# A change to a kernel

A Trainium2 kernel in Tile. Each change is traced through the code before it is run; then its result is given, and at the end why.

## The inputs

From the reference program:

~~~python
D_MODEL = 1024
BATCH = 1
SEQ = 512
DEPTH = 1
GRID_W = 64
CTX_LEN = 256
H_RET = 4
RET_DK = 128
RET_DV = 128
RET_W = H_RET * RET_DV
H_GDN = 4
GDN_DK = 128
GDN_DV = 128
GDN_W = H_GDN * GDN_DV
SHORT_CONV = 3
CHUNK = 128
ROPE_BASE = 10000.0
N_STATE = 2 * RET_W + 2 * GDN_W + 4 * H_GDN
N_QUERY = 2 * RET_W + 2 * GDN_W + 2 * D_MODEL
N_IN = N_STATE + N_QUERY
N_EXPERTS = 64
TOP_K = 8
N_GROUPS = 8
TOPK_GROUPS = 4
D_EXPERT = 256
D_SHARED = 256
ROUTED_SCALE = 2.5
EXPERT_BLOCK = 128
EPS = 1e-6
D_MIX = D_MODEL
CONV_CH = D_MIX // 2
CONV_WIDTH = 31
N_HEADS = 8
HEAD_DIM = (D_MIX - CONV_CH) // N_HEADS
ATTN_W = N_HEADS * HEAD_DIM
NA_ROWS = 8
NA_COLS = 16
QB_W = 16
KB_W = 32
N_EXPERTS_2 = 16
D_EXPERT_2 = 2048
EC_FACTOR = 2
N_MOD = 6
NEG_INF = -1e30
W_IN_COLS = 2 * CONV_CH + 3 * ATTN_W
_drawn_inputs = setup_inputs
def setup_inputs(seed=0):
    out = dict(first_inputs(seed))
    for name, value in second_inputs(seed + 1).items():
        if name != "x":
            out[name + "_2"] = value
    return out
def setup_inputs(seed=0):
    import zlib
    import numpy as np
    out = dict(_drawn_inputs(seed))
    spreads = {}
    factors = {'norm_mix_post': 3.65,
     'norm_ffn_post': 5.486,
     'ret_gn_w': 4.362,
     'gdn_norm_w': 4.1,
     'ctx_2': 3.268,
     'b_mod_2': 4.5,
     'norm_mix_g_2': 8.0,
     'conv_b_2': 8.0,
     'conv_ln_g_2': 8.0,
     'conv_ln_b_2': 8.0,
     'rpb_2': 8.0,
     'norm_ffn_g_2': 8.0}
    for name, (base, spread) in spreads.items():
        noise = np.random.default_rng([zlib.crc32(name.encode()), seed]).standard_normal(out[name].shape)
        drawn = base * np.exp(spread * noise) if base else spread * noise
        out[name] = jnp.asarray(drawn.astype(out[name].dtype))
    for name, factor in factors.items():
        out[name] = (out[name] * factor).astype(out[name].dtype)
    return out
~~~

## The kernel

This version passes the check below. Parts that the changes do not touch are left out, as marked.

~~~python
import itertools
from contextlib import ExitStack
from types import SimpleNamespace
import numpy as np
import concourse.bass as bass
import concourse.tile as tile
from concourse import mybir
from concourse._compat import with_exitstack
F32 = mybir.dt.float32
F32R = mybir.dt.float32r
BF = mybir.dt.bfloat16
I32 = mybir.dt.int32
U32 = mybir.dt.uint32
AF = mybir.ActivationFunctionType
OP = mybir.AluOpType
AX = mybir.AxisListType
PSUM = bass.MemoryType.PSUM
DRAM = bass.MemoryType.DRAM
P = 128
D = 1024
ND = 8
NX = 512
NC_ = 256
NT = 768
EPS = 1e-6
DK = 128
RSQ_DK = DK ** -0.5
C_ID, C_UI, C_LI, C_US, C_LS, C_ONE, C_IOTA = range(7)
N_SQ = 7
O_POS = N_SQ * 128
O_NM = O_POS + 8
O_LS8 = O_NM + 4 * 32
O_TOK = O_LS8 + 64
O_END = O_TOK + 4
O_COS, O_SIN, O_DF, O_DB = 0, 4 * 64, 4 * 64 + 4 * 128, 4 * 64 + 5 * 128
# ... lines 36 to 73 left out
    kept = np.concatenate([sq.transpose(1, 0, 2).reshape(128, N_SQ * 128), pos, nm.reshape(128, 128), ls8, tok], axis=1)
    first = np.concatenate([cos, sin, np.maximum(f - p, 0), np.maximum(p - f, 0)], axis=1)
    return kept.astype(np.float32), first.astype(np.float32)
R_C, R_CC, R_GMIX, R_GFFN, R_CONV, R_RGN, R_GGN = 0, 8, 16, 24, 32, 68, 72
R_C2, R_CC2, R_GMIX2, R_GFFN2, R_CB2, R_LNG, R_LNB = 76, 84, 92, 100, 108, 112, 116
NE, FE, CAP, XB = 64, 256, 128, 32
NE2, FE2, CAP2 = 16, 2048, 64
BIG = float(1 << 20)
NW = 4
TAPS = 16
CLASSES = (("z", 64, 12), ("s", 128, 24), ("u1", 256, 8), ("u2", 512, 12), ("u4", 1024, 30))
class K:
    def __init__(self, ctx, tc, a, out, dbg, stop):
        self.ctx, self.tc, self.a, self.out, self.dbg, self.stop = ctx, tc, a, out, dbg or {}, stop
        self.nc = tc.nc
        self.cp = ctx.enter_context(tc.tile_pool(name="cp", bufs=1))
        self.wp = ctx.enter_context(tc.tile_pool(name="wp", bufs=NW))
        self.up = ctx.enter_context(tc.tile_pool(name="up", bufs=1))
        self.pp = ctx.enter_context(tc.tile_pool(name="pp", bufs=8, space=PSUM))
        self.dp = ctx.enter_context(tc.tile_pool(name="dp", bufs=1, space=DRAM))
        self.uid = 0
        self.chains = []
    def nm(self, s):
        self.uid += 1
        return f"{s}_{self.uid}"
    @staticmethod
    def shaped(v, shape):
        if len(shape) == 2:
            return v.rearrange("p (a b) -> p a b", a=shape[0])
        if len(shape) == 3:
            return v.rearrange("p (a b c) -> p a b c", a=shape[0], b=shape[1])
        if len(shape) == 4:
            return v.rearrange("p (a b c d) -> p a b c d", a=shape[0], b=shape[1], c=shape[2])
        return v
    def ps(self, *shape):
        t = self.pp.tile([P, 512], F32, tag="b", name=self.nm("ps"))
        if not shape:
            return t
        return self.shaped(t[:, :int(np.prod(shape))], shape)
    def u(self, *shape, dt=F32, parts=P, name="u"):
        n = int(np.prod(shape))
        words = (n + 1) // 2 if dt == BF else n
        for tag, size, bufs in CLASSES:
            if words <= size:
                break
        else:
            raise ValueError(shape)
        t = self.up.tile([P, size * (2 if dt == BF else 1)], dt, tag=tag, bufs=bufs, name=self.nm(name))
        return self.shaped(t[:parts, :n], shape)
    def wload(self, src):
        t = self.wp.tile([P, 2048], F32, tag="w", name=self.nm("w"))
        n = int(np.prod(src.shape[1:]))
        v = self.shaped(t[:, :n], tuple(src.shape[1:]))
        self.nc.sync.dma_start(v, src)
        return v
    def wrows(self, name, r0, n):
        return self.wload(self.a[name][r0:r0 + n * P].rearrange("(k p) f -> p k f", p=P))
    def wcols(self, name, c0, n):
        return self.wload(self.a[name][:, c0:c0 + n].rearrange("(k p) f -> p k f", p=P))
    def dump(self, name, ap, *idx):
        if name in self.dbg:
            d = self.dbg[name]
            self.nc.sync.dma_start(d[idx] if idx else d, ap)
    def rsqrt(self, x, n, name="rs"):
        nc = self.nc
        y, si, t = self.u(n, name=name), self.u(n, dt=I32, name="rqi"), self.u(n, name="rqu")
        nc.vector.tensor_scalar(si, x.bitcast(I32), 1, None, op0=OP.logical_shift_right)
        nc.vector.tensor_scalar(y.bitcast(I32), si, -1.0, float(0x5F3759DF), op0=OP.mult, op1=OP.add)
        nc.vector.tensor_mul(t, y, y)
        nc.vector.scalar_tensor_tensor(t, t, -0.5, x, op0=OP.mult, op1=OP.mult)
        nc.vector.scalar_tensor_tensor(y, t, 1.5, y, op0=OP.add, op1=OP.mult)
        nc.vector.tensor_mul(t, y, y)
        nc.vector.tensor_mul(t, t, x)
        c = self.u(n, name="rqc")
        nc.vector.tensor_scalar(c, t, 0.375, -1.25, op0=OP.mult, op1=OP.add)
        nc.vector.tensor_mul(c, c, t)
        nc.vector.scalar_tensor_tensor(y, c, 1.875, y, op0=OP.add, op1=OP.mult)
        return y
    def split(self, x, shape, lo=None, name="sp"):
        hi, low = self.u(*shape, dt=F32R, name=name + "h"), self.u(*shape, dt=F32R, name=name + "l")
        self.nc.scalar.copy(hi, x)
        (lo or self.nc.vector).tensor_sub(low, x, hi.bitcast(F32))
        return hi, low
    @staticmethod
    def three(l, r):
        n = range(len(l))
        return [(l[k][i], r[k][j]) for i, j in ((0, 0), (1, 0), (0, 1)) for k in n]
    def acc_mm(self, ps, pairs):
        n = len(pairs)
        for i, (l, r) in enumerate(pairs):
            self.nc.tensor.matmul(ps, l, r, start=(i == 0), stop=(i == n - 1))
    def transposes(self, ps, srcs, parts=P):
        for i, s in enumerate(srcs):
            self.nc.tensor.transpose(ps[:, i], s, self.ident[:parts, :parts])
    def start(self, *gens):
        self.chains += gens
    def tick(self):
        for g in list(self.chains):
            if next(g, self) is self:
                self.chains.remove(g)
    def drain(self):
        while self.chains:
            self.tick()
    def dense(self, ps, pairs, every=2):
        n = len(pairs)
        for i, (l, r) in enumerate(pairs):
            self.nc.tensor.matmul(ps, l, r, start=(i == 0), stop=(i == n - 1))
            if i % every == every - 1:
                self.tick()
    def paced(self, ps, pairs, every):
        n = len(pairs)
        for i, (l, r) in enumerate(pairs):
            self.nc.tensor.matmul(ps, l, r, start=(i == 0), stop=(i == n - 1))
            if i % every == every - 1:
                self.tick()
                yield
    def setup(self):
# ... lines 191 to 193 left out
        self.cst = cp.tile([P, O_END], F32, name="cst")
# ... lines 195 to 200 left out
        self.col = cp.tile([P, P], F32, name="col")
        nc.vector.tensor_copy(self.col, pt[:, 0])
        bc = cp.tile([P, 24], F32, name="bc24")
        nc.scalar.dma_start(bc, a["heads"].rearrange("(o f) -> o f", o=1).to_broadcast([P, 24]))
        self.lg, self.alog, self.dtb = bc[:, 0:8], bc[:, 8:16], bc[:, 16:24]
    def silu_cols(self, r0, tag):
        nc = self.nc
        cm = self.u(ND, 32, name="cm" + tag)
        nc.gpsimd.memset(cm, 0.0)
        src = self.col[:, r0:r0 + 16]
        e = self.u(16, name="sce")
        nc.scalar.activation(e, src, AF.Exp, scale=-1.0)
        nc.vector.tensor_scalar(e, e, 1.0, None, op0=OP.add)
        nc.vector.reciprocal(e, e)
        nc.vector.tensor_mul(cm[:, :, 0:2], src.rearrange("p (r k) -> p k r", r=2),
                             e.rearrange("p (r k) -> p k r", r=2))
        return cm
    def mod_part(self, w, b, cm, mcol, bk, pause):
        nc = self.nc
        brow = self.u(512, name="brow")
# ... lines 221 to 225 left out
        ps = self.ps()
# ... lines 227 to 243 left out
    def bcast_row(self, cols, name):
        nc = self.nc
        dst = self.u(D, name=name)
        for h in range(2):
            ps = self.ps(4, P)
            for k in range(4):
                dg = self.u(P, name="dg")
                nc.vector.tensor_scalar(dg, self.ident, cols[:, 4 * h + k:4 * h + k + 1], None, op0=OP.mult)
                nc.tensor.matmul(ps[:, k], self.ones, dg, start=True, stop=True)
            nc.scalar.copy(dst[:, h * 512:(h + 1) * 512], ps.rearrange("p a b -> p (a b)"))
        return dst
    def load_bcast(self, name):
        t = self.u(D, name=name)
        self.nc.scalar.dma_start(t, self.a[name].to_broadcast([P, D]))
        return t
    def rms_stats(self, tiles):
        nc, n = self.nc, len(tiles)
        ss = self.u(n, name="ss")
        for t, x in enumerate(tiles):
            junk = self.u(D, name="junk")
            nc.scalar.activation(junk, x, AF.Square, accum_out=ss[:, t:t + 1])
        nc.vector.tensor_scalar(ss, ss, 1.0 / D, EPS, op0=OP.mult, op1=OP.add)
        return self.rsqrt(ss, n)
    def mod_cols(self, gcol, mcol, which_sc, r, tag):
        A = self.cp.tile([P, ND], F32, name="A" + tag)
        self.nc.vector.scalar_tensor_tensor(A, mcol[:, which_sc * 8:which_sc * 8 + 8, r], 1.0, gcol,
                                            op0=OP.add, op1=OP.mult)
        return A
    def normed_T(self, tiles, A, B, name, perm=False):
        return self.feat_T(self.normed(tiles), A, B, name, perm)
    def normed(self, tiles):
        nc = self.nc
        rs = self.rms_stats(tiles)
        xs = []
        for t, x in enumerate(tiles):
            y = self.u(D, name="xs")
            nc.vector.tensor_scalar(y, x, rs[:, t:t + 1], None, op0=OP.mult)
            xs.append(y)
        return xs
    def split_T(self, tiles, per, A, B, name):
        nc, out = self.nc, []
        n = 1024 // per
        for i, big in enumerate(tiles):
            hi, lo = self.u(per, n, dt=F32R, name=name + "h"), self.u(per, n, dt=F32R, name=name + "l")
            for j in range(per):
                k = per * i + j
                nc.scalar.activation(hi[:, j], big[:, j], AF.Identity, scale=A[:, k:k + 1], bias=B[:, k:k + 1])
                nc.vector.tensor_scalar(big[:, j], big[:, j], A[:, k:k + 1], B[:, k:k + 1], op0=OP.mult, op1=OP.add)
            nc.vector.tensor_sub(lo, big, hi.bitcast(F32))
            out += [(hi[:, j], lo[:, j]) for j in range(per)]
        return out
    def feat_T(self, xs, A, B, name, perm=False):
        nc, n = self.nc, len(xs)
        per = 1024 // (n * P)
        views, big = [], None
        for k in range(ND):
            if k % per == 0:
                big = self.u(per, n * P, name=name)
            pt = self.ps(n, P)
            self.transposes(pt, [x[:, k * P:(k + 1) * P] for x in xs])
            dst, src = big[:, k % per], pt.rearrange("p t f -> p (t f)")
            if perm:
                src = src.rearrange("p (r m c) -> p r m c", m=8, c=8)
                dst = dst.rearrange("p (m r c) -> p r m c", m=8, c=8)
            nc.vector.tensor_scalar(dst, src, A[:, k:k + 1], B[:, k:k + 1], op0=OP.mult, op1=OP.add)
            views.append(big[:, k % per])
        return views
    def phase_a(self):
# ... lines 312 to 321 left out
        mcol = self.mcol = cp.tile([P, 48, 2], F32, name="mcol1")
        hc, hx = [], []
        self.start(self.rows_T(ct, hc, "hc"), self.rows_T(xt, hx, "hx"))
        for _ in self.mod_part("w_mod", "b_mod", cm, mcol, 0, 3):
            self.tick()
        self.drain()
        for n in range(2):
            for _ in self.w_split(n, 0):
                pass
        gm = self.col[:, R_GMIX:R_GMIX + 8]
        Ax = self.mod_cols(gm, mcol, 1, 0, "x1")
        Ac = self.mod_cols(gm, mcol, 1, 1, "c1")
        self.hx = self.split_T(hx, 2, Ax, mcol[:, 0:8, 0], "hx")
        self.hc = self.split_T(hc, 4, Ac, mcol[:, 0:8, 1], "hc")
        del hx, hc
        self.ghalf = cp.tile([P, 8], F32, name="ghalf")
        nc.vector.tensor_scalar(self.ghalf, self.col[:, R_RGN:R_RGN + 8], 0.5, None, op0=OP.mult)
        self.yT = [[None, None], [None, None]]
        self.gsp = self.dp.tile([16, P, NX], F32, name="gsp")
        self.start(self.later_mods(cm))
        self.gates_ab()
        gs = [SimpleNamespace(p=p, k=0, v=0, q=0, z=[]) for p in range(2)]
        for g in gs:
# ... lines 345 to 355 left out
    def later_mods(self, cm):
        nc = self.nc
        yield from self.ret_consts()
        for bk in (1, 2):
            yield from self.mod_part("w_mod", "b_mod", cm, self.mcol, bk, 2)
        cm2 = self.silu_cols(R_C2, "2")
        mcol = self.mcol2 = self.cp.tile([P, 48, 2], F32, name="mcol2")
        for bk in range(3):
            yield from self.mod_part("w_mod_2", "b_mod_2", cm2, mcol, bk, 2)
    def w_stream(self, name, tiles, ahead):
        self.w_name, self.w_tiles, self.w_raw, self.w_ready, self.w_ahead = name, tiles, {}, {}, ahead
        self.w_groups = [(i, j) for i, (_, m) in enumerate(tiles) for j in {"a": (0,), "c": (0, 1), "r": (2,)}[m]]
        self.w_at = 0
    def w_in1(self):
        tiles = [(2048, "a")]
        for p in range(2):
            tiles += [(c + 256 * p, "c") for c in (1024, 1536, 3088)]
            tiles += [(4112 + 1024 * b + 256 * (2 * p + i), "c") for i in range(2) for b in range(2)]
            tiles += [(3600 + 256 * p, "c")]
        for p in range(2):
            tiles += [(c + 256 * p, "r") for c in (0, 512, 2064)] + [(2576 + 256 * p, "c")]
        self.w_stream("w_in", tiles, 1)
    def w_fetch(self, i):
        if i < len(self.w_tiles) and i not in self.w_raw:
            c, m = self.w_tiles[i]
            if m == "a":
                self.w_raw[i] = self.u(ND, P, name="wa")
                self.nc.sync.dma_start(self.w_raw[i], self.a[self.w_name][:, c:c + P].rearrange("(k p) f -> p k f", p=P))
            else:
                self.w_raw[i] = self.wcols(self.w_name, c, 256)
    def w_split(self, n, wait):
        for _ in range(wait):
            yield
        if n < len(self.w_groups) and n not in self.w_ready:
            i, j = self.w_groups[n]
            self.w_fetch(i)
            w, res = self.w_raw[i], self.w_ready.setdefault(n, [])
            for h in (range(2) if j == 2 else (0,)):
                src = w[:, 4 * h:4 * h + 4] if j == 2 else w[:, :, j * P:(j + 1) * P]
                res.append(self.split(src, (4, 256) if j == 2 else (ND, P), self.nc.gpsimd, "ws"))
                yield
    def w_next(self):
        n = self.w_at
        self.w_at += 1
        for _ in self.w_split(n, 0):
            pass
        for i in range(self.w_ahead):
            self.w_fetch(self.w_groups[n][0] + 1 + i)
        self.start(self.w_split(n + 1, 2))
        return self.w_ready.pop(n)
    def feat(self, w, j, x, n):
        ps = self.ps()[:, :n]
        self.dense(ps, [(w[:, k, j * P:(j + 1) * P], x[k]) for k in range(ND)], 2 if n == NX else 4)
        return ps
    def feat3(self, w, x, n):
        ps = self.ps()[:, :n]
        self.dense(ps, self.three([(w[0][:, k], w[1][:, k]) for k in range(ND)], x), 6 if n == NX else 12)
        return ps
    def gates_ab(self):
        nc = self.nc
        w = self.w_next()[0]
        sb = self.u(NT, parts=16, name="abT")
        for off, n, x in ((0, NX, self.hx), (NX, NC_, self.hc)):
            nc.scalar.copy(sb[:, off:off + n], self.feat3(w, x, n)[:16])
        self.la = None
        self.start(self.gate_cols(sb))
    def gate_cols(self, sb):
# ... lines 423 to 427 left out
        new = lambda n: cp.tile([P, 6, 8], F32, name=n)
        z, t1 = self.u(6, 8), self.u(6, 8)
        be, la, g, gl, eg, egl, et, neg = [new(n) for n in ("be", "la", "g", "gl", "eg", "egl", "et", "neg")]
# ... lines 431 to 433 left out
        nc.vector.tensor_scalar(be, be, 1.0, None, op0=OP.add)
# ... lines 435 to 463 left out
    def gdn_feats(self, g):
# ... lines 465 to 479 left out
        for j in range(2):
            self.start(self.gdn_q(g, j, self.feat3(self.w_next()[0], self.hx, NX)))
    def conv_silu(self, parts, ct):
        nc = self.nc
        taps = [self.col[:, R_CONV + 12 * i + ct:][:, :1] for i in range(3)]
        ts = []
        for ps, n in parts:
# ... lines 487 to 493 left out
        for t, (_, n) in zip(ts, parts):
# ... lines 495 to 502 left out
        return ts
    def to_rows(self, ts, dsts, scale=1.0):
        pts = []
        for t, d in zip(ts, dsts):
            n = d.shape[1]
            pt = self.ps(n, P)
            self.transposes(pt, [t[:, i * P:(i + 1) * P] for i in range(n)])
            pts.append(pt)
        yield
        for pt, d in zip(pts, dsts):
            self.nc.scalar.activation(d, pt, AF.Copy, scale=scale)
# ... lines 514 to 534 left out
    def to_cols(self, srcs, dsts):
        pts = []
        for s in srcs:
            pt = self.ps(s.shape[1], P)
            self.transposes(pt, [s[:, i] for i in range(s.shape[1])])
            pts.append(pt)
        yield
        for pt, d in zip(pts, dsts):
            self.nc.scalar.copy(d, pt.rearrange("p a b -> p (a b)"))
        yield
    def gdn_k(self, g, j, px, pc):
        ts = yield from self.conv_silu([(px, NX), (pc, NC_)], 4 + 2 * g.p + j)
        ks = [g.Kx[:, j], g.Kc[:, j]]
        yield from self.to_rows(ts, ks)
        yield from self.unit_rows(ks, 1.0)
        yield from self.to_cols(ks, [g.kTx[:, j], g.kTc[:, j]])
        while self.la is None:
            yield
        yield from self.gdn_decay(g, j)
        g.k += 1
    def gdn_v(self, g, j, px, pc):
        ts = yield from self.conv_silu([(px, NX), (pc, NC_)], 8 + 2 * g.p + j)
        yield from self.to_rows(ts, [g.Vx[:, j], g.Vc[:, j]], 0.5)
        g.v += 1
    def gdn_q(self, g, j, px):
        nc = self.nc
        ts = yield from self.conv_silu([(px, NX)], 2 * g.p + j)
# ... lines 562 to 653 left out
    def gdn_scan(self, g):
# ... lines 655 to 659 left out
        def weigh(step):
            for h in range(2):
                n = order[1][step]
                Vw[h, step] = self.u(P, name="vw")
                nc.gpsimd.tensor_scalar(Vw[h, step], g.Vt(h, n), self.beta[:, n, 4 + 2 * p + h:][:, :1], None, op0=OP.mult)
        weigh(0)
        yield
        for step in range(6):
# ... lines 668 to 671 left out
            V = {(d, h): Vw.pop((h, step)) if d else g.Vt(h, n_(0)) for d, h in ch}
# ... lines 673 to 683 left out
            for i, (d, h) in enumerate(ch):
                n = n_(d)
                R = g.Rx[d][:, 4 * h + n] if n < 4 else g.Rc[d][:, 2 * h + n - 4]
# ... lines 687 to 729 left out
    def out_gate(self, g):
        nc = self.nc
        gz = self.u(2, NX, name="gz")
        for j in range(2):
            ps = self.feat3(self.w_next()[0], self.hx, NX)
            nc.scalar.activation(gz[:, j], ps, AF.Tanh, scale=0.5)
            nc.vector.scalar_tensor_tensor(gz[:, j], gz[:, j], 1.0, ps, op0=OP.add, op1=OP.mult)
            g.z.append(gz[:, j])
    def gated(self, g, on, br, c0):
        nc = self.nc
        while len(g.z) < 2:
            yield
        self.yT[br][g.p] = self.u(2, NX, name="yT")
        for j in range(2):
            pt = self.ps(4, P)
            self.transposes(pt, [on[:, j * 4 + n] for n in range(4)])
            yield
            nc.vector.scalar_tensor_tensor(self.yT[br][g.p][:, j], pt.rearrange("p a b -> p (a b)"),
                                           self.ghalf[:, c0 + 2 * g.p + j:][:, :1], g.z[j], op0=OP.mult, op1=OP.mult)
    def gate_spill(self, i):
        nc = self.nc
        dt_, br = 2 * (i // 4) + i % 2, (i // 2) % 2
        ps = self.feat3(self.w_next()[0], self.hx, NX)
        t = self.u(NX, name="gsp")
        nc.scalar.activation(t, ps, AF.Tanh, scale=0.5)
        nc.gpsimd.dma_start(self.gsp[2 * dt_ + br], t)
    def gdn_inverse(self, g):
# ... lines 757 to 764 left out
        T = self.u(32, 32, name="T")
# ... lines 766 to 768 left out
        for _ in range(3):
# ... lines 770 to 785 left out
        def part(Ls, nI, d, b0, out):
            L = Ls[d]
            bs = slice(b0, b0 + nI)
            R, X = self.u(nI, P, name="R"), self.u(nI, 64, name="X")
# ... lines 790 to 856 left out
        parts = [part(Ls, nI, d, b0 + nI * d, out) for Ls, nI, b0, out in ((Lc, 4, 16, g.Rc), (Lx, 8, 0, g.Rx))
                 for d in range(2)]
        live = []
# ... lines 860 to 864 left out
    def ret_consts(self):
# ... lines 866 to 882 left out
        self.rw = cp.tile([P, 3, 8], F32, name="rw")
# ... lines 884 to 889 left out
    def rope(self, ps, t, dst):
        nc = self.nc
        pv = ps.rearrange("p (h r f) -> p h r f", h=2, r=2)
        b, c = self.u(2, 2, 64, name="rpb"), self.u(2, 2, 64, name="rpc")
        nc.vector.tensor_mul(c, pv, self.cos[:, t, None, None, :].to_broadcast([P, 2, 2, 64]))
        for r in range(2):
            nc.vector.tensor_mul(b[:, :, r], pv[:, :, 1 - r], self.sin[:, t, r:r + 1, :].to_broadcast([P, 2, 64]))
        nc.gpsimd.tensor_add(dst, c.rearrange("p h r f -> p h (r f)"), b.rearrange("p h r f -> p h (r f)"))
    def ret_feats(self, r):
# ... lines 899 to 904 left out
        for what, ts in (("k", 6), ("v", 6), ("q", 4)):
            w = self.w_next()
            for t in range(ts):
# ... lines 908 to 912 left out
                if what == "v" or t >= 4:
                    X, C = (r.Vx, r.Vc) if what == "v" else (r.Kx, r.Kc)
# ... lines 915 to 990 left out
        yield
        yield from self.gated(r, o, 0, 0)
    def mix_out(self):
        nc = self.nc
        mT, parts = [self.u(2, NX, name="mT") for _ in range(4)], []
        raw = [[self.wrows(n, 256 * i, 2) for i in range(2)] for n in ("w_gdn_out", "w_ret_out")]
        for br in (1, 0):
            while self.yT[br][0] is None or self.yT[br][1] is None or (br == 0 and self.chains):
                self.tick()
            ws = [self.split(raw[1 - br][h // 2][:, h % 2], (D,), nc.gpsimd, "wm") for h in range(4)]
            ys = []
            for y in self.yT[br]:
                hi, lo = self.split(y, (2, NX), name="ym")
                ys += [(hi[:, j], lo[:, j]) for j in range(2)]
            for dt_ in range(8):
                t, m = self.u(NX, name="gt"), mT[dt_ // 2][:, dt_ % 2]
                nc.scalar.dma_start(t, self.gsp[2 * dt_ + br])
                ps = self.ps()
                self.dense(ps, self.three([[v[:, dt_ * P:(dt_ + 1) * P] for v in ws[h]] for h in range(4)], ys), 6)
                if br:
                    nc.vector.scalar_tensor_tensor(m, t, 1.0, ps, op0=OP.add, op1=OP.mult)
                else:
# ... lines 1013 to 1017 left out
                    if dt_ % 2:
                        hi, lo = self.split(mT[dt_ // 2], (2, NX), name="mp")
                        parts += [(hi[:, j], lo[:, j]) for j in range(2)]
        return parts
    def square_split(self, raw, hf, wait):
        if hf == 0:
            self.wsq = [[], []]
        for w in raw:
            for _ in range(wait):
                yield
            hi, lo = self.split(w[:, :, hf * 512:hf * 512 + 512], (2, 512), self.nc.gpsimd, "wq")
            self.wsq[hf] += [(hi[:, j], lo[:, j]) for j in range(2)]
    def square_mm(self, x, raw, step):
        for hf in range(2):
            while len(self.wsq[hf]) < ND:
                self.tick()
            if hf == 0:
                self.start(self.square_split(raw, 1, 2))
            for t in range(4):
                ps = self.ps()
                self.dense(ps, self.three([[v[:, t * P:(t + 1) * P] for v in x[k]] for k in range(ND)], self.wsq[hf]), 6)
                step(t, hf, ps)
    def phase_b(self):
        nc, a, cp, mcol, mT = self.nc, self.a, self.cp, self.mcol, self.mT
        self.h2d = self.dp.tile([NX, D], F32, name="h2d")
        self.acc = self.dp.tile([NX, D], F32, name="acc")
# ... lines 1044 to 1047 left out
        G = self.bcast_row(mcol[:, 16:24, 0], "G1")
        nc.vector.scalar_tensor_tensor(G, G, 0.5, gb, op0=OP.mult, op1=OP.mult)
        A = self.mod_cols(self.col[:, R_GFFN:R_GFFN + 8], mcol, 4, 0, "f1")
        Ar, Br = self.bcast_row(A, "Ar"), self.bcast_row(mcol[:, 24:32, 0], "Br")
        self.route_setup()
        hT, mixed = [None] * 4, [[self.u(2, name="ss")] for _ in range(4)]
        def step(t, hf, ps):
            m = self.u(512, name="mx")
            nc.scalar.activation(self.u(512, name="junk2"), ps, AF.Square, scale=0.5, accum_out=mixed[t][0][:, hf:hf + 1])
            nc.vector.tensor_mul(m, ps, G[:, hf * 512:hf * 512 + 512])
            mixed[t].append(m)
            if hf:
                hT[t] = self.u(ND, P, name="h2T")
                self.start(self.to_experts(t, mixed[t], Ar, Br, hT[t]))
# ... lines 1062 to 1070 left out
        for e in range(NE + 2):
# ... lines 1072 to 1074 left out
                i = (e + 2) % 4
                if e + 2 == NE:
                    idx, sw = self.over_slots(self.xk[:, 0])
                    st[NE] = self.ex_gather(self.xg[i], idx, sw)
                else:
                    if i == 0:
                        self.slots(e + 2)
                    st[e + 2] = self.ex_gather(self.xg[i], self.sidx[:, i:i + 1], self.sw[:, i:i + 1])
            if e < NE:
                wg, wu = [self.wload(a[n][e].rearrange("(k p) f -> p k f", p=P)) for n in ("w_gate", "w_up")]
                wd = self.load_down(a["w_down"][e])
            elif e == NE:
                wg, wu, wd = self.over_weights(nc.sync.value_load(self.xe[:, 0:1], min_val=0, max_val=NE - 1))
            if e <= NE:
                st[e]["wd"] = wd
                self.ex_gu(st[e], wg, 0)
            if e > 0:
                self.ex_hT(st[e - 1])
            if e <= NE:
                self.ex_gu(st[e], wu, 1)
            if e + 1 <= NE:
                self.ex_T(st[e + 1])
# ... lines 1097 to 1101 left out
            if e == NE - 4:
                gb = self.load_bcast("norm_ffn_post")
                G = self.bcast_row(mcol[:, 40:48, 0], "G2")
# ... lines 1105 to 1127 left out
        nc, mcol = self.nc, self.mcol2
# ... lines 1129 to 1157 left out
        B, self.hp = mcol[:, 0:8, 0], []
# ... lines 1159 to 1169 left out
    def to_experts(self, t, mixed, Ar, Br, hT):
# ... lines 1171 to 1177 left out
        for hf in range(2):
# ... lines 1179 to 1198 left out
        ps = self.ps()
# ... lines 1200 to 1202 left out
        yield from self.route(t, lg)
    def rows_T(self, tiles, bigs, name):
        nc, n = self.nc, len(tiles)
        per = 1024 // (n * P)
# ... lines 1207 to 1222 left out
    def route_setup(self):
# ... lines 1224 to 1239 left out
        self.cnt = cp.tile([NE, 1], F32, name="cnt")
# ... lines 1241 to 1279 left out
        wts, ws = self.wts[:, t], self.u(1, name="ws")
        nc.vector.tensor_mul(wts, sc, sel)
        nc.vector.tensor_reduce(ws, wts, axis=AX.X, op=OP.add)
        nc.vector.reciprocal(ws, ws)
        nc.vector.tensor_scalar(wts, wts, ws, 2.5, op0=OP.mult, op1=OP.mult)
# ... lines 1285 to 1290 left out
    def w_parts(self, aux, w, r):
        nc = self.nc
        nc.vector.tensor_copy(aux[:, :, :, 3], w)
        nc.vector.tensor_sub(r, w, aux[:, :, :, 3])
        nc.vector.tensor_copy(aux[:, :, :, 4], r)
        nc.vector.tensor_sub(r, r, aux[:, :, :, 4])
        nc.vector.tensor_copy(aux[:, :, :, 5], r)
    def slot_cols(self, ps, n):
        nc = self.nc
        idx, f, w = self.u(n, dt=I32, name="sidx"), self.u(n, name="sf"), self.u(n, name="sw")
        c = self.u(n, 6, name="sc")
        nc.vector.tensor_copy(c, ps)
        nc.vector.tensor_scalar(f, c[:, :, 2], -BIG, BIG, op0=OP.mult, op1=OP.add)
        nc.vector.tensor_add(f, f, c[:, :, 0])
        nc.vector.tensor_add(idx, f, c[:, :, 1])
        nc.vector.tensor_add(w, c[:, :, 3], c[:, :, 4])
        nc.vector.tensor_add(w, w, c[:, :, 5])
        return idx, w
    def slots(self, e0):
        for _ in self.slots_steps(e0):
            pass
    def slots_steps(self, e0):
        nc = self.nc
        ps, G = self.ps(4, 6), []
        for i in range(4):
            G.append(self.u(4, P, dt=BF, name="G"))
            nc.vector.tensor_tensor(G[i], self.iota4, self.pm[:, :, e0 + i:e0 + i + 1].to_broadcast([P, 4, P]), op=OP.is_equal)
            if i % 2:
                yield
        for i in range(4):
            self.acc_mm(ps[:, i], [(G[i][:, t], self.aux[:, t, e0 + i]) for t in range(4)])
        yield
        self.sidx, self.sw = self.slot_cols(ps, 4)
        yield
    def first(self, st):
        while self.routed < 4:
            yield
        yield from self.slots_steps(0)
        for i in range(2):
            st[i] = self.ex_gather(self.xg[i], self.sidx[:, i:i + 1], self.sw[:, i:i + 1])
    def load_down(self, src):
        ts = [self.u(D, name="wd") for _ in range(2)]
        for k in range(2):
            self.nc.sync.dma_start(ts[k], src[k * P:(k + 1) * P])
        return ts
    def ex_gather(self, xg, idx, sw):
        self.nc.gpsimd.indirect_dma_start(out=xg, out_offset=None, in_=self.h2d,
                                          in_offset=bass.IndirectOffsetOnAxis(ap=idx, axis=0),
                                          bounds_check=NX - 1, oob_is_err=False)
        return {"xg": xg, "idx": idx, "sw": sw}
    def ex_T(self, s):
        nc = self.nc
        s["xT"] = self.u(ND, P, name="xT")
        for h in range(2):
            pt = self.ps(4, P)
            self.transposes(pt, [s["xg"][:, (4 * h + k) * P:(4 * h + k + 1) * P] for k in range(4)])
            if h == 0:
                nc.scalar.copy(s["xT"][:, 0:4], pt)
            else:
                nc.vector.tensor_copy(s["xT"][:, 4:8], pt)
    def ex_gu(self, s, w, i):
        nc = self.nc
        if i == 0:
            s["ps"] = self.ps(2, FE)
        self.acc_mm(s["ps"][:, i], [(s["xT"][:, k], w[:, k]) for k in range(ND)])
        if i == 1:
            h = s["h"] = self.u(FE, name="eh")
            nc.scalar.activation(h, s["ps"][:, 0], AF.Silu)
            nc.vector.tensor_mul(h, h, s["ps"][:, 1])
    def ex_hT(self, s):
        pt = self.ps(2, P)
        self.transposes(pt, [s["h"][:, k * P:(k + 1) * P] for k in range(2)])
        s["hT"] = self.u(2, P, name="ehT")
        self.nc.vector.tensor_copy(s["hT"], pt)
    def ex_down(self, s):
        nc = self.nc
        y = self.u(D, name="ey")
        for hf in range(2):
            ps = self.ps()
            self.acc_mm(ps, [(s["hT"][:, k], s["wd"][k][:, hf * 512:(hf + 1) * 512]) for k in range(2)])
            if hf == 0:
                nc.scalar.activation(y[:, 0:512], ps, AF.Copy, scale=s["sw"])
            else:
                nc.vector.tensor_scalar(y[:, 512:], ps, s["sw"], None, op0=OP.mult)
        nc.gpsimd.indirect_dma_start(out=self.acc, out_offset=bass.IndirectOffsetOnAxis(ap=s["idx"], axis=0),
                                     in_=y, in_offset=None, bounds_check=NX - 1, oob_is_err=False, compute_op=OP.add)
    def shared(self, hT):
        nc = self.nc
        wg, wu = self.wcols("w_sh_gate", 0, 256), self.wcols("w_sh_up", 0, 256)
# ... lines 1380 to 1399 left out
    def over_plan(self):
        nc, a = self.nc, self.a
        pT, wT = self.u(NX, parts=NE, name="pmT"), self.u(NX, parts=NE, name="wT")
        for src, dst in ((self.pm, pT), (self.wts, wT)):
# ... lines 1404 to 1423 left out
        self.nX = self.cp.tile([1, 1], I32, name="nX")
        nc.vector.tensor_scalar(self.nX, pe[0:1, 1:2], -1.0, 0.0, op0=OP.add, op1=OP.max)
        iox = self.sq(C_IOTA)[:NE, 0:XB]
        M = self.u(3, XB, parts=NE, name="ovM")
# ... lines 1428 to 1443 left out
        for t in range(4):
            self.acc_mm(px[:, t], [(vs[b][0][:, t * P:(t + 1) * P], M[:, b]) for b in range(3)])
            self.acc_mm(pw[:, t], [(vs[b][1][:, t * P:(t + 1) * P], M[:, b]) for b in range(3)])
        yield
        xk = self.xk = self.u(XB, 8, name="xk")
# ... lines 1449 to 1452 left out
        ef, ei = self.u(XB, parts=1, name="eidf"), self.cp.tile([1, XB], I32, name="eid")
        self.xe = ei
        pe3 = pe[0:1, 32:32 + 3 * XB].rearrange("p (b x) -> p x b", b=3)
        nc.vector.tensor_reduce(ef, pe3, axis=AX.X, op=OP.add)
        nc.vector.tensor_copy(ei, ef)
        self.xkd = self.dp.tile([XB, P, 8], F32, name="xkd")
        self.xed = self.dp.tile([XB, 1], I32, name="eidd")
        nc.scalar.dma_start(self.xkd.rearrange("x p t -> p x t"), xk)
        nc.scalar.dma_start(self.xed.rearrange("x o -> o x"), ei)
    def over_weights(self, e):
        a = self.a
        wg, wu = [self.wload(a[m][bass.ds(e, 1)].rearrange("o (k p) f -> p (o k) f", p=P)) for m in ("w_gate", "w_up")]
        return wg, wu, self.load_down(a["w_down"][bass.ds(e, 1)].rearrange("o r f -> (o r) f"))
    def over_slots(self, k8):
        nc = self.nc
        aux, r = self.u(4, 1, 6, dt=BF, name="oaux"), self.u(4, 1, name="ores")
        nc.vector.tensor_copy(aux[:, :, 0, 0:3], self.aux[:, :, 0, 0:3])
        self.w_parts(aux, k8[:, 4:8].rearrange("p (t o) -> p t o", o=1), r)
        G = self.u(4, P, dt=BF, name="G")
        nc.vector.tensor_tensor(G, self.iota4, k8[:, 0:4, None].to_broadcast([P, 4, P]), op=OP.is_equal)
        ps = self.ps(1, 6)
        self.acc_mm(ps[:, 0], [(G[:, t], aux[:, t, 0]) for t in range(4)])
        return self.slot_cols(ps, 1)
    def overflow(self):
        nc, tc = self.nc, self.tc
        n = nc.values_load(self.nX, min_val=0, max_val=XB - 1)
        with tc.For_i(0, n, 1) as x:
            k8 = self.u(8, name="k8")
            nc.sync.dma_start(k8, self.xkd[bass.ds(x + 1, 1)].rearrange("o p t -> p (o t)"))
            cell = self.u(1, dt=I32, parts=1, name="cell")
            nc.sync.dma_start(cell, self.xed[bass.ds(x + 1, 1)])
            wg, wu, wd = self.over_weights(nc.sync.value_load(cell, min_val=0, max_val=NE - 1))
            idx, sw = self.over_slots(k8)
# ... lines 1486 to 1492 left out
    def ctx2_rows(self):
# ... lines 1494 to 1497 left out
        gm, mcol = self.col[:, R_GMIX2:R_GMIX2 + 8], self.mcol2
        self.A2x = self.mod_cols(gm, mcol, 1, 0, "x2")
        Ac = self.mod_cols(gm, mcol, 1, 1, "c2")
# ... lines 1501 to 1507 left out
        self.cw = cp.tile([P, P], F32, name="cw")
# ... lines 1509 to 1512 left out
        nc, hc = self.nc, self.hc2
# ... lines 1514 to 1524 left out
    def phase_c(self):
        nc, a = self.nc, self.a
        mcol = self.mcol2
        h = self.hp
        ys, taps = self.conv_mixer(h)
        qkv, rest = self.attn_proj(h, itertools.islice(taps, TAPS))
        self.attention(qkv, rest, itertools.chain(taps, self.conv_tail(ys)))
# ... lines 1532 to 1551 left out
    def conv_taps(self, i, vs, y):
        nc = self.nc
        for k in range(31):
            for j in range(2):
                tap = self.cw[:, 4 * k + 2 * i + j:][:, :1]
                if k == 0:
                    nc.vector.tensor_scalar(y[:, j], vs[j][:, 0:NX], tap, None, op0=OP.mult)
                else:
                    nc.vector.scalar_tensor_tensor(y[:, j], vs[j][:, k:k + NX], tap, y[:, j], op0=OP.mult, op1=OP.add)
            yield
# ... lines 1562 to 1607 left out
    def attn_proj(self, h, taps):
# ... lines 1609 to 1611 left out
        V = [self.u(2, 512, name="av") for _ in range(2)]
# ... lines 1613 to 1630 left out
        for _ in half(0):
            next(taps, None)
        for _ in taps:
# ... lines 1634 to 1642 left out
        def bias(hd):
            bts[hd] = self.u(6, 64, name="bt")
            nc.scalar.dma_start(bts[hd], a["rpbt"][hd].rearrange("p (m f) -> p m f", m=6))
        def mask(u):
            hd, n = units[u]
            if n == 0 and hd + 1 < 8:
                bias(hd + 1)
            dl = (2, 1, 1, 0)[n]
            bm = self.u(4, 8, 8, name="bm")
            nc.gpsimd.tensor_add(bm, bts[hd][:, dl:dl + 4].rearrange("p m (r c) -> p m r c", r=8),
                                 nmask[:, n].to_broadcast([P, 4, 8, 8]))
            st[u] = {"bm": bm}
        def scores(u):
            hd, n = units[u]
            i, j, b, g0 = hd // 4, (hd // 2) % 2, 64 * (hd % 2), (0, 1, 3, 4)[n]
            ps = self.ps()
            q = qT[i][b:b + 64, j, n * P:(n + 1) * P]
            nc.tensor.matmul(ps[:, 0:256], q, kT[i][b:b + 64, j, 64 * g0:64 * g0 + 256], start=True, stop=True)
            nc.tensor.matmul(ps[:, 256:512], q, self.kc[b:b + 64, 2 * i + j], start=True, stop=True)
            nc.vector.tensor_add(ps[:, 0:256], ps[:, 0:256], st[u]["bm"].rearrange("p m r c -> p (m r c)"))
            mx = st[u]["mx"] = self.u(1, name="amx")
            nc.vector.tensor_reduce(mx, ps, axis=AX.X, op=OP.max, negate=True)
            st[u]["ps"] = ps
        def probs(u):
            hd, n = units[u]
            if n == 0:
                sums[hd] = self.u(4, name="asm")
            e = st[u]["e"] = self.u(512, name="as")
            nc.scalar.activation(e, st[u]["ps"], AF.Exp, bias=st[u]["mx"], accum_out=sums[hd][:, n:n + 1])
        def turn(u):
            pt = self.ps(4, P)
            self.transposes(pt, [st[u]["e"][:, c * P:(c + 1) * P] for c in range(4)])
            pT = st[u]["pT"] = self.u(4, P, name="apT")
            nc.scalar.copy(pT, pt)
# ... lines 1677 to 1689 left out
        def gather(pr):
            pt = self.ps(4, P)
            self.transposes(pt, [ot[n // 2][:, n % 2, pr * P:(pr + 1) * P] for n in range(4)])
            if pr % 2 == 0:
                ya[:] = [self.u(2, NX, dt=F32R, name="ya" + c) for c in "hl"]
            turned = lambda v: v[:, pr % 2].rearrange("p (r m c) -> p m r c", m=8, c=8)
            src = pt.rearrange("p n (m r c) -> p (n m) r c", m=2, c=8)
            nc.scalar.copy(turned(ya[0]), src)
            nc.vector.tensor_sub(turned(ya[1]), src, turned(ya[0].bitcast(F32)))
            self.ya.append([v[:, pr % 2] for v in ya])
# ... lines 1700 to 1728 left out
        for _ in fill:
            pass
    def phase_d(self):
        nc, cp, mcol = self.nc, self.cp, self.mcol2
# ... lines 1733 to 1739 left out
        A = self.mod_cols(self.col[:, R_GFFN2:R_GFFN2 + 8], mcol, 4, 0, "f2")
        G = self.bcast_row(mcol[:, 16:24, 0], "G21")
# ... lines 1742 to 1748 left out
        hs, sums = [None] * 4, [self.u(2, name="ss") for _ in range(4)]
        def step(t, hf, ps):
            hh, m = slice(hf * 512, hf * 512 + 512), self.u(512, name="mx")
            x = self.x2[t][:, hh]
            nc.vector.tensor_mul(m, ps, G[:, hh])
            nc.vector.tensor_add(x, x, m)
            nc.scalar.activation(self.u(512, name="junk2"), x, AF.Square, accum_out=sums[t][:, hf:hf + 1])
            if hf:
                hs[t] = self.u(D, name="h4")
                self.start(self.afford(t, sums[t], Ar, Br, hs[t], wr, aff))
# ... lines 1759 to 1763 left out
        xT = self.expert2_in(0, hs)
# ... lines 1765 to 1767 left out
    def split_row(self, cols, name):
        nc = self.nc
        dst, ps = self.u(512, name=name), self.ps(4, P)
        for j in range(2):
            for k in range(4):
                dg = self.u(P, name="dg")
                nc.vector.tensor_scalar(dg, self.ident, cols[:, 4 * j + k:4 * j + k + 1], None, op0=OP.mult)
                nc.tensor.matmul(ps[64 * j:64 * j + 64, k], self.ones[:, 0:64], dg, start=True, stop=True,
                                 tile_position=(0, 64 * j))
        nc.scalar.copy(dst, ps.rearrange("p a b -> p (a b)"))
        return dst
# ... lines 1779 to 1799 left out
        ps = self.ps()
# ... lines 1801 to 1831 left out
    def expert2_in(self, e, hs):
# ... lines 1833 to 1842 left out
        xg, xT = self.u(4, P, name="xg2"), self.u(2, 4, CAP2, name="xT2")
        nc.vector.tensor_copy(xg.rearrange("p a b -> p (a b)"), px)
        pt = self.ps(4, P)
        self.transposes(pt, [xg[:, c] for c in range(4)])
        nc.scalar.copy(xT, pt.rearrange("p c (j s) -> p j c s", j=2))
        xT = xT.rearrange("p j c s -> p (j c) s")
        return xT
    def expert2_back(self, e):
        nc = self.nc
        Gw, GT = self.u(4, 2, CAP2, name="Gw2"), self.u(4, P, name="GT2")
        for t in range(4):
            for j in range(2):
                self.tc.keep_in_program_order(nc.vector.tensor_scalar(
                    Gw[:, t, j], self.sq(C_IOTA)[:, :CAP2], self.sl2[:, t, e:e + 1], self.wt2[:, t, e:e + 1],
                    op0=OP.is_equal, op1=OP.mult))
        pt = self.ps(4, P)
        self.transposes(pt, [Gw[:, t].rearrange("p j s -> p (j s)") for t in range(4)])
        nc.scalar.copy(GT, pt)
        return GT
    def load2(self, src):
        i = self.nload
        self.nload += 1
        if "wuuuwuu"[i % 7] == "w":
            t = self.wp.tile([P, 2048], F32, tag="w", name=self.nm("w"))
            self.nc.sync.dma_start(self.shaped(t, (2, 1024)), src)
            return [t[:, 0:1024], t[:, 1024:2048]]
        ts = [self.u(1024, name="wu") for _ in range(2)]
        for j in range(2):
            self.nc.sync.dma_start(ts[j], src[:, j])
        return ts
    def expert2(self, e, xT, gh, nxt):
        nc, a = self.nc, self.a
        pgu = [[self.ps() for _ in range(2)] for _ in range(2)]
        for gi, n in enumerate(("w_gate_2", "w_up_2")):
            for k in range(ND):
                w = self.load2(a[n][e, k * P:(k + 1) * P].rearrange("p (j f) -> p j f", j=2))
                for c in range(2):
                    for j in range(2):
                        nc.tensor.matmul(pgu[gi][c][64 * j:64 * j + 64], xT[:, k], w[j][:, c * 512:(c + 1) * 512],
                                         start=(k == 0), stop=(k == ND - 1), tile_position=(0, 64 * j))
        hid = self.u(2, 512, name="hid")
# ... lines 1884 to 1892 left out
        py = self.ps()
# ... lines 1894 to 1928 left out
    def run(self):
        self.phase_a()
        self.phase_b()
        self.phase_c()
        self.phase_d()
@with_exitstack
def body(ctx, tc, a, out, dbg=None, stop=99):
    k = K(ctx, tc, a, out, dbg, stop)
    k.run()
# ... lines 1938 to 1963 left out
def kernel(**inputs):
    import concourse.bacc as bacc
    from concourse.bass_utils import run_bass_kernel_spmd
    nc = bacc.Bacc("TRN2", target_bir_lowering=False, num_devices=1)
    arrays = {f"in_{k}": v for k, v in layout(inputs).items()}
    a = {k[3:]: nc.dram_tensor(k, v.shape, F32, kind="ExternalInput").ap() for k, v in arrays.items()}
    out = nc.dram_tensor("out_0", (NX, D), F32, kind="ExternalOutput").ap()
    with tile.TileContext(nc) as tc:
        body(tc, a, out)
    r = run_bass_kernel_spmd(nc, [arrays], core_ids=[0])
    return r.results[0]["out_0"].reshape(1, NX, D)
~~~

## The check

Each version is built for the chip and then run in the instruction-level simulator with its race detector on. The run must end, and the outputs must be finite and agree with the reference within bounds. A version can fail by a data race, a semaphore race, a deadlock, NaN or inf, wrong values, a read of memory that it has not written, or a refusal by the build. The simulator fills memory that was never written with NaN and refuses most reads of bytes that still belong to an earlier tile. Tile gives a tile its slot at its first write; tiles of one tag take their slots in the order in which the code first writes them, while other ready work may be reordered; a deadlock over slots is found when the kernel is built.

## Change 1, to the kernel above

~~~diff
--- before.py
+++ after.py
@@ -80,8 +80,9 @@
 NE2, FE2, CAP2 = 16, 2048, 64
 BIG = float(1 << 20)
 NW = 4
+LOADS = "wpuwp"
 TAPS = 16
-CLASSES = (("z", 64, 12), ("s", 128, 24), ("u1", 256, 8), ("u2", 512, 12), ("u4", 1024, 30))
+CLASSES = (("z", 64, 12), ("s", 128, 24), ("u1", 256, 8), ("u2", 512, 12), ("u4", 1024, 24), ("p4", 1024, 6))
 class K:
     def __init__(self, ctx, tc, a, out, dbg, stop):
         self.ctx, self.tc, self.a, self.out, self.dbg, self.stop = ctx, tc, a, out, dbg or {}, stop
@@ -110,11 +111,11 @@
         if not shape:
             return t
         return self.shaped(t[:, :int(np.prod(shape))], shape)
-    def u(self, *shape, dt=F32, parts=P, name="u"):
+    def u(self, *shape, dt=F32, parts=P, name="u", kind=None):
         n = int(np.prod(shape))
         words = (n + 1) // 2 if dt == BF else n
         for tag, size, bufs in CLASSES:
-            if words <= size:
+            if words <= size and kind in (None, tag):
                 break
         else:
             raise ValueError(shape)
@@ -149,8 +150,8 @@
         nc.vector.tensor_mul(c, c, t)
         nc.vector.scalar_tensor_tensor(y, c, 1.875, y, op0=OP.add, op1=OP.mult)
         return y
-    def split(self, x, shape, lo=None, name="sp"):
-        hi, low = self.u(*shape, dt=F32R, name=name + "h"), self.u(*shape, dt=F32R, name=name + "l")
+    def split(self, x, shape, lo=None, name="sp", kind=None):
+        hi, low = [self.u(*shape, dt=F32R, name=name + c, kind=kind) for c in "hl"]
         self.nc.scalar.copy(hi, x)
         (lo or self.nc.vector).tensor_sub(low, x, hi.bitcast(F32))
         return hi, low
@@ -280,11 +281,11 @@
             nc.vector.tensor_scalar(y, x, rs[:, t:t + 1], None, op0=OP.mult)
             xs.append(y)
         return xs
-    def split_T(self, tiles, per, A, B, name):
+    def split_T(self, tiles, per, A, B, name, kind=None):
         nc, out = self.nc, []
         n = 1024 // per
         for i, big in enumerate(tiles):
-            hi, lo = self.u(per, n, dt=F32R, name=name + "h"), self.u(per, n, dt=F32R, name=name + "l")
+            hi, lo = [self.u(per, n, dt=F32R, name=name + c, kind=kind) for c in "hl"]
             for j in range(per):
                 k = per * i + j
                 nc.scalar.activation(hi[:, j], big[:, j], AF.Identity, scale=A[:, k:k + 1], bias=B[:, k:k + 1])
@@ -332,7 +333,7 @@
         Ax = self.mod_cols(gm, mcol, 1, 0, "x1")
         Ac = self.mod_cols(gm, mcol, 1, 1, "c1")
         self.hx = self.split_T(hx, 2, Ax, mcol[:, 0:8, 0], "hx")
-        self.hc = self.split_T(hc, 4, Ac, mcol[:, 0:8, 1], "hc")
+        self.hc = self.split_T(hc, 4, Ac, mcol[:, 0:8, 1], "hc", "p4")
         del hx, hc
         self.ghalf = cp.tile([P, 8], F32, name="ghalf")
         nc.vector.tensor_scalar(self.ghalf, self.col[:, R_RGN:R_RGN + 8], 0.5, None, op0=OP.mult)
@@ -392,7 +393,7 @@
             w, res = self.w_raw[i], self.w_ready.setdefault(n, [])
             for h in (range(2) if j == 2 else (0,)):
                 src = w[:, 4 * h:4 * h + 4] if j == 2 else w[:, :, j * P:(j + 1) * P]
-                res.append(self.split(src, (4, 256) if j == 2 else (ND, P), self.nc.gpsimd, "ws"))
+                res.append(self.split(src, (4, 256) if j == 2 else (ND, P), self.nc.gpsimd, "ws", (None if h else "p4")))
                 yield
     def w_next(self):
         n = self.w_at
@@ -997,7 +998,7 @@
         for br in (1, 0):
             while self.yT[br][0] is None or self.yT[br][1] is None or (br == 0 and self.chains):
                 self.tick()
-            ws = [self.split(raw[1 - br][h // 2][:, h % 2], (D,), nc.gpsimd, "wm") for h in range(4)]
+            ws = [self.split(raw[1 - br][h // 2][:, h % 2], (D,), nc.gpsimd, "wm", "p4") for h in range(4)]
             ys = []
             for y in self.yT[br]:
                 hi, lo = self.split(y, (2, NX), name="ym")
@@ -1025,7 +1026,7 @@
         for w in raw:
             for _ in range(wait):
                 yield
-            hi, lo = self.split(w[:, :, hf * 512:hf * 512 + 512], (2, 512), self.nc.gpsimd, "wq")
+            hi, lo = self.split(w[:, :, hf * 512:hf * 512 + 512], (2, 512), self.nc.gpsimd, "wq", (None if hf else "p4"))
             self.wsq[hf] += [(hi[:, j], lo[:, j]) for j in range(2)]
     def square_mm(self, x, raw, step):
         for hf in range(2):
@@ -1081,7 +1082,7 @@
                         self.slots(e + 2)
                     st[e + 2] = self.ex_gather(self.xg[i], self.sidx[:, i:i + 1], self.sw[:, i:i + 1])
             if e < NE:
-                wg, wu = [self.wload(a[n][e].rearrange("(k p) f -> p k f", p=P)) for n in ("w_gate", "w_up")]
+                wg, wu = [self.load_up(a[n][e], i) for i, n in enumerate(("w_gate", "w_up"))]
                 wd = self.load_down(a["w_down"][e])
             elif e == NE:
                 wg, wu, wd = self.over_weights(nc.sync.value_load(self.xe[:, 0:1], min_val=0, max_val=NE - 1))
@@ -1328,6 +1329,15 @@
         yield from self.slots_steps(0)
         for i in range(2):
             st[i] = self.ex_gather(self.xg[i], self.sidx[:, i:i + 1], self.sw[:, i:i + 1])
+    def load_up(self, src, i):
+        src = src.rearrange("(k p) f -> p k f", p=P)
+        if i == 0:
+            w = self.wload(src)
+            return [w[:, k] for k in range(ND)]
+        ts = [self.u(4, FE, name="wu", kind="p4") for _ in range(2)]
+        for j in range(2):
+            self.nc.sync.dma_start(ts[j], src[:, 4 * j:4 * j + 4])
+        return [ts[k // 4][:, k % 4] for k in range(ND)]
     def load_down(self, src):
         ts = [self.u(D, name="wd") for _ in range(2)]
         for k in range(2):
@@ -1352,7 +1362,7 @@
         nc = self.nc
         if i == 0:
             s["ps"] = self.ps(2, FE)
-        self.acc_mm(s["ps"][:, i], [(s["xT"][:, k], w[:, k]) for k in range(ND)])
+        self.acc_mm(s["ps"][:, i], [(s["xT"][:, k], w[k]) for k in range(ND)])
         if i == 1:
             h = s["h"] = self.u(FE, name="eh")
             nc.scalar.activation(h, s["ps"][:, 0], AF.Silu)
@@ -1462,6 +1472,7 @@
     def over_weights(self, e):
         a = self.a
         wg, wu = [self.wload(a[m][bass.ds(e, 1)].rearrange("o (k p) f -> p (o k) f", p=P)) for m in ("w_gate", "w_up")]
+        wg, wu = [[w[:, k] for k in range(ND)] for w in (wg, wu)]
         return wg, wu, self.load_down(a["w_down"][bass.ds(e, 1)].rearrange("o r f -> (o r) f"))
     def over_slots(self, k8):
         nc = self.nc
@@ -1862,11 +1873,12 @@
     def load2(self, src):
         i = self.nload
         self.nload += 1
-        if "wuuuwuu"[i % 7] == "w":
+        kind = LOADS[i % len(LOADS)]
+        if kind == "w":
             t = self.wp.tile([P, 2048], F32, tag="w", name=self.nm("w"))
             self.nc.sync.dma_start(self.shaped(t, (2, 1024)), src)
             return [t[:, 0:1024], t[:, 1024:2048]]
-        ts = [self.u(1024, name="wu") for _ in range(2)]
+        ts = [self.u(1024, name="wu", kind=kind + "4") for _ in range(2)]
         for j in range(2):
             self.nc.sync.dma_start(ts[j], src[:, j])
         return ts
~~~

### Trace

1. The hunks in order.
- `LOADS = "wpuwp"` is new; `CLASSES` cuts tag "u4" from 30 to 24 slots and adds tag "p4", 1024 words, 6 slots.
- `u` gains `kind`, which selects the tag.
- `split` passes `kind` to its hi and lo tiles.
- `split_T` does the same.
- `phase_a`: `self.hc` goes to "p4".
- `w_split`: the split with h = 0 goes to "p4", h = 1 stays in "u4".
- `mix_out`: the four `ws` splits go to "p4".
- `square_split`: the splits of hf = 0 go to "p4".
- Expert loop: `wg`, `wu` come from `load_up`.
- New `load_up`: gate weights in tag "w", up weights in two "p4" tiles of shape (4, 256).
- `ex_gu` indexes `w[k]` in place of `w[:, k]`.
- `over_weights` turns `wg`, `wu` into lists.
- `load2` chooses "w", "p4" or "u4" by `LOADS`.

2. Space and tag choice. Before, 30 slots of 4096 bytes gave 122,880 bytes per partition; after, 24 + 6 slots give the same 122,880. With `kind=None` the loop stops at the first fitting class, so "u4" wins before "p4". With `kind="p4"` every request here is 1024 words (4·256, 8·128, `D`, 2·512), which fits. Both totals match.

3. Does `self.hc` leave enough of "p4"? `split_T(hc, 4, ...)` indexes `k = per * i + j` over the 8 columns of `Ac`, so `hc` holds 2 tiles and the call makes 2 × 2 = 4 tiles. Their readers are `feat3(w, x, n)` in `gates_ab` and later projections in `gdn_feats` and `ret_feats`. Those lines are partly left out. While `hc` lives, 6 − 4 = 2 slots remain, one hi/lo pair.

4. The start of `phase_a`. The code runs `w_split(n, 0)` for n = 0 and 1 before `split_T`. Whatever the group mode, h = 0 runs first, so each group puts 2 tiles in "p4".
- Group 0: tiles 1 and 2. Group 1: tiles 3 and 4.
- `hc` i = 0: tiles 5 and 6. `hc` i = 1: tiles 7 and 8.
- Tiles of one tag are first written in code order, so tiles 7 and 8 need two of the first six released.

The call that sets up `w_groups` is left out. The printed `gates_ab` takes group 0 through `self.w_next()[0]` and reads rows `[:16]` of the product, which matches entry `(2048, "a")` of `w_in1`.

5. Who releases tiles 1 and 2? `w = self.w_next()[0]` is read in
`for off, n, x in ((0, NX, self.hx), (NX, NC_, self.hc)): ... self.feat3(w, x, n)`.
The second trip runs `three(l, r)`, giving pairs `(l[k][i], r[k][j])` for k = 0..7. The first round, (0, 0), at k = 4 reads `w[0][:, 4]` together with `self.hc[4][0]`, which is `hi[:, 0]` of i = 1, tile 7. That matmul reads tile 1, so tile 1 is not released until it has run, and it cannot run until tile 7 is written. Round (1, 0) reads `w[1][:, k]`, tile 2, with the same `hc` hi tiles, so tile 2 also waits on tile 7. These are data dependencies and do not depend on the schedule.

6. Can tiles 3 and 4 go first? Group 1 is `(1024, "c")`, j = 0, the first GDN key projection. `gdn_k(g, j, px, pc)` takes both an `hx` and a context product, but the lines of `gdn_feats` that form them are left out. The printed lines are enough without them: group 1 leaves `w_ready` only at the second `w_next`, and `gates_ab` makes the first, so every matmul that reads tiles 3 and 4 is written after the `gates_ab` matmuls. The Trainium skill, page "PSUM — Partial Sum Buffer", states that matmuls start and complete in program order on TensorE. The scheduler may reorder ready work, so that alone is not proof. For the slots to free, group 1 would have to be read against `hx` only, which disagrees with the `pc` argument of `gdn_k`. With `pc` formed from `hc`, all eight k are read, tile 7 among them.

7. Tiles 5 and 6 are `hc` for k = 0..3. Tile 5 is read in round (1, 0) of the same accumulation group, after the k = 4 matmul of round (0, 0); tile 6 is read in round (0, 1), later still. Both belong to the group that stalls on tile 7. So all six slots are held by tiles whose last reader needs tile 7, and tile 7 needs a slot. The cycle is: write of tile 7 → release of a slot → matmul reading tile 7.

8. A further pressure point in the same stream. `w_next` starts `w_split(n + 1, 2)`; for n = 0 group 1 is already in `w_ready`, so nothing is added. From n = 1 on, the split of group n + 1 is traced while `dense` ticks through group n. With `hc` holding 4 slots, that split would wait for group n's pair to be released. That serialises, and group n's matmuls do not depend on the new split unless an engine queue holds them behind it.

9. `mix_out`, a second case, whose lines for this count are printed. `ws` makes 4 splits, 8 tiles in "p4", against 6 slots. For `dt_` = 0 the group runs `three` over h = 0..3: round (0, 0) reads `ws[3][0]`, the seventh tile of the eight. Each of `ws[0..2]` is read again for `dt_` = 0..7, and in rounds (1, 0) and (0, 1) of every group that also needs `ws[3]`. For `ws[0][0]` the last reader is in round (0, 1), after the h = 3 matmul of round (0, 0) into the same `ps`. Eight tiles must live together in six slots, on every schedule.

10. `square_split` with hf = 0. `square_mm` loops until `len(self.wsq[hf])` reaches 8; each `w` adds 2 entries, so 4 splits and 8 tiles go to "p4". Each group t reads all 8 entries over k = 0..7, again 8 live tiles for 6 slots.

11. `load_up` and `ex_gu`. `ts[k // 4][:, k % 4]` maps k = 0 to `ts[0][:, 0]`, k = 5 to `ts[1][:, 1]`, k = 7 to `ts[1][:, 3]`; `ts[j]` holds `src[:, 4j:4j+4]`, so the rows agree. Each expert needs 2 slots and releases them after `ex_gu(..., 1)`. The comprehension's `i` is local and leaves the outer `i` untouched. `over_weights` returns lists, which suits `w[k]`; the call of `ex_gu` in `overflow` is left out.

12. `load2`. i = 0..4 gives "w", "p4", "u4", "w", "p4"; `kind + "4"` names existing tags, and both tiles are written by DMA before the matmuls of that k. Whether 24 slots suffice for "u4" cannot be summed from the printed lines.

13. Forecast. The shapes and indices are sound and space is unchanged. The first fault in program order is the "p4" cycle of steps 5 to 7, which leans partly on `pc` coming from `hc`. Steps 9 and 10 show the same shortage from printed lines alone, certain on every schedule. A deadlock over slots is found when the kernel is built, so the version should fail there as a deadlock.

Verdict before the run: it deadlocks (chance of passing: 3 in 100).

### Result

The version deadlocked.

~~~text
DeadlockException: Deadlock detected!
Tile hch_76_357 (needed by I-359, InstActivation from kernel.py::291) is waiting for a slot of tag 'p4' of pool 'up' (bufs=6); all of that tag's slots are held by hch_74_346, hcl_75_347, wsh_61_304, wsh_64_310, wsl_62_305, wsl_65_311.
Tile w_167_878 (needed by I-879, InstDMACopy from kernel.py::128) is waiting for a slot of tag 'w' of pool 'wp' (bufs=4); all of that tag's slots are held by w_129_706, w_166_876, w_63_308, w_91_455.
If the tiles on a line above must be live at the same time, raise bufs= for their tag or give some of them another tag.
  line 1983, in kernel: with tile.TileContext(nc) as tc:
~~~

## Trying a fix

Steps 4 to 7 found it: `hch_76_357`, the seventh "p4" tile, waits while `wsh_61`, `wsl_62`, `wsh_64`, `wsl_65`, `hch_74` and `hcl_75` hold bufs=6. Steps 9 and 10 need eight slots too. One count, moved from "u4" to "p4", cures all three within the old space.

~~~diff
--- before.py
+++ after.py
@@ -83,5 +83,5 @@
 LOADS = "wpuwp"
 TAPS = 16
-CLASSES = (("z", 64, 12), ("s", 128, 24), ("u1", 256, 8), ("u2", 512, 12), ("u4", 1024, 24), ("p4", 1024, 6))
+CLASSES = (("z", 64, 12), ("s", 128, 24), ("u1", 256, 8), ("u2", 512, 12), ("u4", 1024, 22), ("p4", 1024, 8))
 class K:
     def __init__(self, ctx, tc, a, out, dbg, stop):
~~~

Eight "p4" slots hold four `hc` tiles and two weight pairs, and later the eight tiles of `ws` or of `wsq[0]`. The total stays 30 slots of 4096 bytes. The risk is "u4" at 22: its peak in left-out lines of phases A and C cannot be counted. Eight tiles that once shared its 30 slots now live in "p4" in the crowded phases, so the room left there should match, but phase C may reveal a second shortage. Chance of passing: 77 in 100.

The patched version deadlocked.

~~~text
DeadlockException: Deadlock detected!
Tile w_1089_5162 (needed by I-5163, InstDMACopy from kernel.py::128) is waiting for a slot of tag 'w' of pool 'wp' (bufs=4); all of that tag's slots are held by w_1011_4813, w_1051_5014, w_898_4232, w_956_4523.
Tile wsl_918_4325 (needed by I-4327, InstTensorTensor from kernel.py::156) is waiting for a slot of tag 'u4' of pool 'up' (bufs=22); all of that tag's slots are held by QE_575_2806, QE_576_2807, R_837_3856, R_842_3905, cst1_80_379, gK_454_2310, gV_528_2617, gkT_456_2312, gz_865_4100, hxh_66_318, hxh_68_325, hxh_70_332, hxh_72_339, hxl_67_319, hxl_69_326, hxl_71_333, hxl_73_340, qs_761_3509, qs_762_3510, rKx_893_4227, wsh_917_4324, yT_717_3324.
[cut]
~~~

### A second try, on top of the first

The first fault is gone; the one it hid, or that 22 slots brought nearer, now shows. "u4" (bufs=22) is full, eight slots by the `hx` splits and one by `wsh_917`, whose partner `wsl_918` finds none. In `w_split`, `None if h else "p4"` sends the h = 1 pair of a mode "r" group to "u4". Projections need both pairs, while `hx`, `QE`, `R`, `gK` and others stay held. The "w" line is likely a consequence; the message is cut after the "u4" line. The repair must give the h = 1 pair a place: four `hc` tiles and four of one such group fill "p4" exactly, and the next group can wait for the present one. `square_split` repeats the slip with hf = 1: its eight tiles can follow the hf = 0 eight through "p4". More "u4" slots would starve step 9.

~~~diff
--- before.py
+++ after.py
@@ -394,5 +394,5 @@
             for h in (range(2) if j == 2 else (0,)):
                 src = w[:, 4 * h:4 * h + 4] if j == 2 else w[:, :, j * P:(j + 1) * P]
-                res.append(self.split(src, (4, 256) if j == 2 else (ND, P), self.nc.gpsimd, "ws", (None if h else "p4")))
+                res.append(self.split(src, (4, 256) if j == 2 else (ND, P), self.nc.gpsimd, "ws", "p4"))
                 yield
     def w_next(self):
@@ -1027,5 +1027,5 @@
             for _ in range(wait):
                 yield
-            hi, lo = self.split(w[:, :, hf * 512:hf * 512 + 512], (2, 512), self.nc.gpsimd, "wq", (None if hf else "p4"))
+            hi, lo = self.split(w[:, :, hf * 512:hf * 512 + 512], (2, 512), self.nc.gpsimd, "wq", "p4")
             self.wsq[hf] += [(hi[:, j], lo[:, j]) for j in range(2)]
     def square_mm(self, x, raw, step):
~~~

Without `wsh_917` the listed holders take 21 of 22 "u4" slots, and no weight split asks for that tag in these streams. In "p4", 4 + 4 = 8 fits, and a following group waits only for matmuls that do not need it. The same holds for hf = 1 after hf = 0. One free "u4" slot is thin: the retention tiles of left-out lines, or phase C, may still exceed 22. Space is unchanged. Chance of passing: 62 in 100.

The patched version passed the check.

The run confirms the last split: with both `h` pairs and both `hf` halves in "p4", eight slots there and 22 in "u4" suffice for the check; the patched version was not run on a chip. That every group fits while `hc` lives rests on left-out lines. So does the reason why the other 21 holders of "u4" in the second message stay held; the message gives only their names. The first try's expectation that the room left in "u4" should match did not hold: with 22 slots there, the second deadlock came. The patch cures the shortage. It gives up some overlap: a later mode "r" group while `hc` lives, and hf = 1 after hf = 0, wait for earlier readers. No run tested the `square_split` hunk alone, so it is unproven.

## Why change 1 failed

The rule is Tile's: a slot frees only after its tile's last reader, so tiles that such a reader needs together must fit in their tag at once. In the original kernel the 30 shared "u4" slots protected these lines, since room left by one kind of tile served any other. Change 1 kept the total but divided it, and a free slot of one tag cannot serve the other.

The second fault follows the same rule: each tag needs room for those of its own tiles that must be live at the same time. After the first repair "u4" had two slots fewer and still carried one pair of each mode "r" group beside the long-lived tiles. Sending that pair to "p4" lets a later group wait for readers that do not depend on it, which delays but closes no cycle.

On a chip. The build stops while the instructions are being ordered, so no program exists and nothing reaches a chip.

The trace in hindsight. Steps 4, 5 and 7 hold and decided the first deadlock. Step 4 rested on the left-out setup of `w_groups`. Step 6 rested on left-out lines of `gdn_feats`, so its sentence that the printed lines are enough without them claims too much; the message settles that this pair was not released first by naming it among the holders. The shortages of steps 9 and 10 were never shown by a message; the patched version gives both eight slots. Step 12's doubt was about "u4": 22 slots proved too few while the h = 1 pair stayed there, and enough in the patched version. No run settled whether 24 would do with change 1 as written.

To carry over. When a change moves tiles into a new pool tag with few slots, list that tag's tiles in write order and count how many one accumulation group needs together, hi/lo pairs included. Then add the tiles written before the last of these whose own last readers cannot run until it is written, such as weights split ahead of time (here 6 + 2). That count must not exceed `bufs`. A tile written later may wait for a slot, and is not counted, if the readers it waits for do not depend on it. Count the tag that gave up the slots in the same way, with the tiles that stay in it.
